# Background-lane order and pacing of the triangular-inverse merge and the delta-rule scan in a hybrid encoder kernel

A Trainium2 kernel in Tile, reviewed for correctness before it was run.

## The reference

~~~python
import math
import jax
import jax.numpy as jnp
from jax import lax
import numpy as np
D_MODEL = 2048
BATCH = 1
SEQ = 512
DEPTH = 2
GRID_W = 64
EPS = 1e-6
A_HEADS = 8
A_DK = 128
A_DV = 128
A_CHUNK = 64
CONV_W = 5
B_HEADS = 8
B_KV_HEADS = 2
B_HD = 128
Q_BLOCK = 128
ROPE_THETA = 10000.0
C_WIDTH = 2048
C_GROUPS = 16
C_CHUNK = 128
A_W = A_HEADS * A_DK
B_W = B_HEADS * B_HD
B_KV_W = B_KV_HEADS * B_HD
IN0_SIZES = (A_W, A_W, A_HEADS * A_DV, A_HEADS * A_DV, 4 * A_HEADS, B_W, B_KV_W, B_KV_W, B_W)
kernel_name = "hybrid_deltanet_gqa_gmlp_encoder"
def rms_norm(x, g):
    xf = x.astype(jnp.float32)
    y = xf * lax.rsqrt(jnp.mean(xf * xf, axis=-1, keepdims=True) + EPS)
    return (y * g.astype(jnp.float32)).astype(x.dtype)
def layer_norm(x, g, b):
    xf = x.astype(jnp.float32)
    mu = jnp.mean(xf, axis=-1, keepdims=True)
    var = jnp.mean(jnp.square(xf - mu), axis=-1, keepdims=True)
    y = (xf - mu) * lax.rsqrt(var + EPS) * g.astype(jnp.float32) + b.astype(jnp.float32)
    return y.astype(x.dtype)
def l2norm(t):
    tf = t.astype(jnp.float32)
    return tf * lax.rsqrt(jnp.sum(tf * tf, axis=-1, keepdims=True) + EPS)
def split_cols(t, sizes):
    offs = []
    acc = 0
    for s in sizes[:-1]:
        acc += s
        offs.append(acc)
    return jnp.split(t, offs, axis=-1)
def centred_dwconv(x, w):
    pad = w.shape[0] // 2
    return lax.conv_general_dilated(
        x, w[:, None, :].astype(x.dtype), window_strides=(1,), padding=[(pad, pad)],
        dimension_numbers=("NWC", "WIO", "NWC"), feature_group_count=x.shape[-1])
def gated_delta_chunked(q, k, v, g, beta):
    f32 = jnp.float32
    bsz, nh, L, dk = q.shape
    dv = v.shape[-1]
    C = A_CHUNK
    n = L // C
    q = (q.astype(f32) * (dk ** -0.5)).reshape(bsz, nh, n, C, dk)
    k = k.astype(f32).reshape(bsz, nh, n, C, dk)
    v = v.astype(f32).reshape(bsz, nh, n, C, dv)
    g = jnp.cumsum(g.astype(f32).reshape(bsz, nh, n, C), axis=-1)
    beta = beta.astype(f32).reshape(bsz, nh, n, C)
    idx = jnp.arange(C)
    incl = idx[:, None] >= idx[None, :]
    strict = idx[:, None] > idx[None, :]
    decay = jnp.exp(jnp.where(incl, g[..., :, None] - g[..., None, :], -jnp.inf))
    k_beta = k * beta[..., None]
    m = jnp.where(strict, jnp.einsum('bhnid,bhnjd->bhnij', k_beta, k) * decay, 0.0)
    eye = jnp.eye(C, dtype=f32)
    t_inv = lax.linalg.triangular_solve(eye + m, jnp.broadcast_to(eye, m.shape),
                                        left_side=True, lower=True, unit_diagonal=True)
    u = jnp.einsum('bhnij,bhnje->bhnie', t_inv, v * beta[..., None])
    w = jnp.einsum('bhnij,bhnjd->bhnid', t_inv, k_beta * jnp.exp(g)[..., None])
    attn = jnp.einsum('bhnid,bhnjd->bhnij', q, k) * decay
    q_dec = q * jnp.exp(g)[..., None]
    k_dec = k * jnp.exp(g[..., -1:] - g)[..., None]
    g_last = jnp.exp(g[..., -1])
    xs = tuple(jnp.moveaxis(t, 2, 0) for t in (q_dec, k_dec, u, w, attn, g_last))
    def step(S, inp):
        q_c, k_c, u_c, w_c, a_c, gl_c = inp
        v_new = u_c - jnp.einsum('bhcd,bhde->bhce', w_c, S)
        o_c = jnp.einsum('bhcd,bhde->bhce', q_c, S) + jnp.einsum('bhij,bhje->bhie', a_c, v_new)
        S = S * gl_c[..., None, None] + jnp.einsum('bhcd,bhce->bhde', k_c, v_new)
        return S, o_c
    S0 = jnp.zeros((bsz, nh, dk, dv), f32)
    _, o = lax.scan(step, S0, xs)
    return jnp.moveaxis(o, 0, 2).reshape(bsz, nh, L, dv)
def mixer_a(aq, ak, av, agate, alog_in, conv_w, a_log, dt_bias, onorm_g):
    bsz, L, _ = aq.shape
    qkv = jax.nn.silu(centred_dwconv(jnp.concatenate([aq, ak, av], axis=-1), conv_w))
    q, k, v = split_cols(qkv, (A_W, A_W, A_HEADS * A_DV))
    q = l2norm(jnp.transpose(q.reshape(bsz, L, A_HEADS, A_DK), (0, 2, 1, 3)))
    k = l2norm(jnp.transpose(k.reshape(bsz, L, A_HEADS, A_DK), (0, 2, 1, 3)))
    v = jnp.transpose(v.reshape(bsz, L, A_HEADS, A_DV), (0, 2, 1, 3))
    a_f, a_b, b_f, b_b = jnp.split(alog_in.astype(jnp.float32), 4, axis=-1)
    def log_decay(a, d):
        gd = -jnp.exp(a_log[d].astype(jnp.float32)) * jax.nn.softplus(a + dt_bias[d].astype(jnp.float32))
        return jnp.transpose(gd, (0, 2, 1))
    def flip(t):
        return jnp.flip(t, axis=2)
    o_f = gated_delta_chunked(q, k, v, log_decay(a_f, 0), jnp.transpose(jax.nn.sigmoid(b_f), (0, 2, 1)))
    o_b = flip(gated_delta_chunked(flip(q), flip(k), flip(v), flip(log_decay(a_b, 1)),
                                   flip(jnp.transpose(jax.nn.sigmoid(b_b), (0, 2, 1)))))
    o = jnp.transpose(o_f + o_b, (0, 2, 1, 3))
    o = rms_norm(o, onorm_g).reshape(bsz, L, A_HEADS * A_DV)
    return (o * jax.nn.silu(agate.astype(jnp.float32))).astype(aq.dtype)
def axial_rope_tables(L):
    rows = L // GRID_W
    t = jnp.arange(rows * GRID_W)
    row = (t // GRID_W).astype(jnp.float32)
    col = (t % GRID_W).astype(jnp.float32)
    n_freq = B_HD // 4
    inv = ROPE_THETA ** (-jnp.arange(n_freq, dtype=jnp.float32) / n_freq)
    ang = jnp.concatenate([row[:, None] * inv, col[:, None] * inv], axis=-1)
    return jnp.cos(ang), jnp.sin(ang)
def apply_axial_rope(x, cos, sin):
    xf = x.astype(jnp.float32)
    nf = B_HD // 4
    half = B_HD // 2
    c = cos[None, :, None, :]
    s = sin[None, :, None, :]
    def rot(xh, cc, ss):
        x1 = xh[..., :nf]
        x2 = xh[..., nf:]
        return jnp.concatenate([x1 * cc - x2 * ss, x2 * cc + x1 * ss], axis=-1)
    out = jnp.concatenate([rot(xf[..., :half], c[..., :nf], s[..., :nf]),
                           rot(xf[..., half:], c[..., nf:], s[..., nf:])], axis=-1)
    return out.astype(x.dtype)
def mixer_b(bq, bk, bv, bgate, qn_g, kn_g):
    bsz, L, _ = bq.shape
    grp = B_HEADS // B_KV_HEADS
    q = rms_norm(bq.reshape(bsz, L, B_HEADS, B_HD), qn_g)
    k = rms_norm(bk.reshape(bsz, L, B_KV_HEADS, B_HD), kn_g)
    v = bv.reshape(bsz, L, B_KV_HEADS, B_HD)
    cos, sin = axial_rope_tables(L)
    q = apply_axial_rope(q, cos, sin)
    k = apply_axial_rope(k, cos, sin)
    q = jnp.moveaxis(q.reshape(bsz, L // Q_BLOCK, Q_BLOCK, B_KV_HEADS, grp, B_HD), 1, 0)
    scale = B_HD ** -0.5
    def attend(qb):
        s = jnp.einsum('bqkgd,bskd->bkgqs', qb, k, preferred_element_type=jnp.float32) * scale
        p = jax.nn.softmax(s, axis=-1)
        return jnp.einsum('bkgqs,bskd->bqkgd', p.astype(v.dtype), v)
    o = lax.map(attend, q)
    o = jnp.moveaxis(o, 0, 1).reshape(bsz, L, B_W)
    return o * jax.nn.silu(bgate)
def hybrid_layer(x, norm_g, w_in, conv_w, a_log, dt_bias, a_onorm_g, qn_g, kn_g, w_out):
    h = rms_norm(x, norm_g)
    aq, ak, av, agate, alog_in, bq, bk, bv, bgate = split_cols(h @ w_in, IN0_SIZES)
    ya = mixer_a(aq, ak, av, agate, alog_in, conv_w, a_log, dt_bias, a_onorm_g)
    yb = mixer_b(bq, bk, bv, bgate, qn_g, kn_g)
    return x + jnp.concatenate([ya, yb.astype(ya.dtype)], axis=-1) @ w_out
def gmlp_layer(x, norm_g, w_in, ln_g, ln_b, w_s, b_s, w_out):
    bsz, L, _ = x.shape
    h = rms_norm(x, norm_g)
    u, v, gate = jnp.split(h @ w_in, 3, axis=-1)
    u = jax.nn.gelu(u, approximate=False)
    v = layer_norm(jax.nn.gelu(v, approximate=False), ln_g, ln_b)
    n = L // C_CHUNK
    cg = C_WIDTH // C_GROUPS
    vc = v.reshape(bsz, n, C_CHUNK, C_GROUPS, cg)
    s = jnp.einsum('gts,bnsgc->bntgc', w_s, vc) + jnp.transpose(b_s)[None, None, :, :, None]
    z = u * s.reshape(bsz, L, C_WIDTH) * jax.nn.silu(gate)
    return x + z @ w_out
def setup_inputs(seed: int = 0) -> dict:
    key = jax.random.key(seed)
    ks = jax.random.split(key, 20)
    ne = (DEPTH + 1) // 2
    no = DEPTH // 2
    f32 = jnp.float32
    def nrm(k, shape, scale):
        return jax.random.normal(k, shape, f32) * scale
    in0 = sum(IN0_SIZES)
    x = nrm(ks[0], (BATCH, SEQ, D_MODEL), 1.0)
    norm0_g = 1.0 + nrm(ks[1], (ne, D_MODEL), 0.02)
    w_in0 = nrm(ks[2], (ne, D_MODEL, in0), D_MODEL ** -0.5)
    conv0_w = nrm(ks[3], (ne, CONV_W, 3 * A_W), CONV_W ** -0.5)
    a_log0 = jnp.log(jax.random.uniform(ks[4], (ne, 2, A_HEADS), f32, 1.0, 16.0))
    dt = jnp.exp(jax.random.uniform(ks[5], (ne, 2, A_HEADS), f32, math.log(1e-3), math.log(1e-1)))
    dt_bias0 = dt + jnp.log(-jnp.expm1(-dt))
    a_onorm_g0 = 1.0 + nrm(ks[6], (ne, A_DV), 0.02)
    b_qnorm_g0 = 1.0 + nrm(ks[7], (ne, B_HD), 0.02)
    b_knorm_g0 = 1.0 + nrm(ks[8], (ne, B_HD), 0.02)
    w_out0 = nrm(ks[9], (ne, A_HEADS * A_DV + B_W, D_MODEL), (A_HEADS * A_DV + B_W) ** -0.5)
    norm1_g = 1.0 + nrm(ks[10], (no, D_MODEL), 0.02)
    w_in1 = nrm(ks[11], (no, D_MODEL, 3 * C_WIDTH), D_MODEL ** -0.5)
    c_ln_g1 = 1.0 + nrm(ks[12], (no, C_WIDTH), 0.02)
    c_ln_b1 = nrm(ks[13], (no, C_WIDTH), 0.02)
    c_ws1 = nrm(ks[14], (no, C_GROUPS, C_CHUNK, C_CHUNK), C_CHUNK ** -0.5)
    c_bs1 = 1.0 + nrm(ks[15], (no, C_GROUPS, C_CHUNK), 0.01)
    w_out1 = nrm(ks[16], (no, C_WIDTH, D_MODEL), C_WIDTH ** -0.5)
    return {"x": x, "norm0_g": norm0_g, "w_in0": w_in0, "conv0_w": conv0_w, "a_log0": a_log0,
            "dt_bias0": dt_bias0, "a_onorm_g0": a_onorm_g0, "b_qnorm_g0": b_qnorm_g0,
            "b_knorm_g0": b_knorm_g0, "w_out0": w_out0, "norm1_g": norm1_g, "w_in1": w_in1,
            "c_ln_g1": c_ln_g1, "c_ln_b1": c_ln_b1, "c_ws1": c_ws1, "c_bs1": c_bs1, "w_out1": w_out1}
def reference(x, norm0_g, w_in0, conv0_w, a_log0, dt_bias0, a_onorm_g0, b_qnorm_g0, b_knorm_g0, w_out0,
              norm1_g, w_in1, c_ln_g1, c_ln_b1, c_ws1, c_bs1, w_out1):
    for layer in range(DEPTH):
        i = layer // 2
        if layer % 2 == 0:
            x = hybrid_layer(x, norm0_g[i], w_in0[i], conv0_w[i], a_log0[i], dt_bias0[i],
                             a_onorm_g0[i], b_qnorm_g0[i], b_knorm_g0[i], w_out0[i])
        else:
            x = gmlp_layer(x, norm1_g[i], w_in1[i], c_ln_g1[i], c_ln_b1[i], c_ws1[i], c_bs1[i], w_out1[i])
    return x
_drawn_inputs = setup_inputs
def setup_inputs(seed=0):
    import zlib
    import numpy as np
    out = dict(_drawn_inputs(seed))
    spreads = {}
    factors = {'norm0_g': 3.696,
     'a_onorm_g0': 5.965,
     'b_qnorm_g0': 8.0,
     'b_knorm_g0': 8.0,
     'norm1_g': 3.789,
     'c_ln_g1': 8.0,
     'c_ln_b1': 8.0,
     'c_bs1': 8.0}
    for name, (base, spread) in spreads.items():
        noise = np.random.default_rng([zlib.crc32(name.encode()), seed]).standard_normal(out[name].shape)
        drawn = base * np.exp(spread * noise) if base else spread * noise
        out[name] = jnp.asarray(drawn.astype(out[name].dtype))
    for name, factor in factors.items():
        out[name] = (out[name] * factor).astype(out[name].dtype)
    return out
~~~

## The kernel before

This version passed the check below.

Parts that the change does not touch are left out, as marked.

~~~python
from contextlib import ExitStack
import concourse.bass as bass
import concourse.tile as tile
from concourse import mybir
from concourse.masks import make_identity
from concourse._compat import with_exitstack
F32 = mybir.dt.float32
F32R = mybir.dt.float32r
AF = mybir.ActivationFunctionType
ALU = mybir.AluOpType
AX = mybir.AxisListType
P = 128
D = 2048
T = 512
NT = T // P
KT = D // P
H = 8
C = 64
NC = T // C
EPS = 1e-6
RSQ = 128.0 ** -0.5
@with_exitstack
def encoder(ctx: ExitStack, tc: tile.TileContext, x, norm0_g, w_in0, conv0_w, a_log0, dt_bias0,
# ... lines 24 to 29 left out
    sb = ctx.enter_context(tc.tile_pool(name="sb", bufs=1))
    ps = ctx.enter_context(tc.tile_pool(name="ps", bufs=1, space=bass.MemoryType.PSUM))
    dr = ctx.enter_context(tc.tile_pool(name="dr", bufs=1, space=bass.MemoryType.DRAM))
# ... lines 33 to 36 left out
    def big(s, shape, dt=F32):
        return sb.tile(shape, dt, tag="big", bufs=8, name=uid(s))
    def m4(s, shape, dt=F32):
        return sb.tile(shape, dt, tag="m4", bufs=6, name=uid(s))
    def st(s, shape, dt=F32):
        return sb.tile(shape, dt, tag="st", bufs=12, name=uid(s))
    def tiny(s, shape):
        return sb.tile(shape, F32, tag="tiny", bufs=8, name=uid(s))
    def acc(s="acc"):
        return ps.tile([P, 512], F32, tag="acc", bufs=4, name=uid(s))
    def aux(s="aux"):
        return ps.tile([P, 512], F32, tag="aux", bufs=2, name=uid(s))
    def chain(s="chain"):
        return ps.tile([P, 512], F32, tag="chain", bufs=2, name=uid(s))
    def cst(s, shape, dt=F32):
        return sb.tile(shape, dt, tag=s, bufs=1, name=s)
    mm = nc.tensor.matmul
    ident = cst("ident", [P, P])
    make_identity(nc, ident)
    nhalf = cst("nhalf", [P, 16])
    nc.gpsimd.memset(nhalf, -0.5)
    ones = cst("ones", [P, P])
    nc.gpsimd.memset(ones, 1.0)
    def rsqrt(o, i):
        nc.gpsimd.tensor_tensor(o, i, nhalf[: i.shape[0], : i.shape[1]], op=ALU.pow)
    def transpose(o, i, k=P):
        nc.tensor.transpose(out=o, in_=i, identity=ident[:k, :k])
    al_d = dr.tile([3, 16, T], F32, name="al_d")
    kv_d = dr.tile([T, 2, 1024], F32, name="kv_d")
    g1_d = dr.tile([2, H, 4, C, C], F32, name="g1_d")
    g2_d = dr.tile([2, H, 4, C, C], F32, name="g2_d")
    u_d = dr.tile([P, 2, C * C], F32, name="u_d")
    e_d = dr.tile([3, P, 1024], F32, name="e_d")
    o_d = dr.tile([2, T, 1024], F32, name="o_d")
    ag_d = dr.tile([T, 1024], F32, name="ag_d")
    bg_d = dr.tile([H, P, T], F32, name="bg_d")
    bq_d = dr.tile([T, 1024], F32, name="bq_d")
    bk_d = dr.tile([T, 256], F32, name="bk_d")
    yb_d = dr.tile([H, P, T], F32, name="yb_d")
    x1_d = dr.tile([T, D], F32, name="x1_d")
    class Lane:
        def __init__(self, width):
            self.todo, self.credit, self.width = [], 0.0, width
        def add(self, gen, par=False):
            self.todo.append([gen, 0, par])
        def active(self):
            n = 1
            while n < min(self.width, len(self.todo)) and self.todo[n][2] and self.todo[n - 1][2]:
                n += 1
            return self.todo[:n]
        def busy(self):
            return any(z[1] <= 1 for z in self.active())
        def run(self, budget, w=1.0):
            for z in self.active():
                z[1] -= w
            self.credit = min(self.credit + budget, 1.0)
            while self.credit > 0:
                z = next((z for z in self.active() if z[1] < 0.35), None)
                if z is None:
                    self.credit = min(self.credit, 0.0)
                    return
                try:
                    c = next(z[0])
                except StopIteration:
                    self.todo.remove(z)
                    continue
                if c < 0:
                    z[1] = -c
                else:
                    self.credit -= c
        def drain(self):
            while self.todo:
                self.run(1.0)
    RATE = 0.42
    RATES = {'V0': 0.44, 'K1': 0.36, 'BG0': 0.44, 'BQ0': 0.46, 'A1': 0.4, 'Q1': 0.38, 'K0': 0.38}
    ST = [1, 4, 6, 9, 11, 14]
    front, back, side = Lane(2), Lane(4), Lane(1)
    done, pend = set(), []
    def spill(dst, src, wait=4, eng=None):
        pend.append([wait, dst, src, eng or nc.sync])
    def stored(key, wait=4):
        pend.append([wait, None, key, None])
    def tick(w=1.0):
        for z in pend:
            z[0] -= w
        while pend and pend[0][0] < 0.35:
            _, dst, src, eng = pend.pop(0)
            if dst is None:
                done.add(src)
            else:
                eng.dma_start(dst, src)
    def sub(w, dve):
        dve *= w
        tick(w)
        if front.busy() and back.busy():
            f = 0.75 if ("scan", 1) in done else 0.35 if len(front.todo) <= 4 else 0.45 if "W" in done else 0.55
            front.run(f * dve, w)
            back.run((1.0 - f) * dve, w)
        else:
            front.run(dve, w)
            back.run(dve, w)
        side.run(1.0, w)
    groups = []
    def group(name, w, c0, n, tr=False):
        groups.append((name, w, c0, n, tr))
    group("A2", wi0, 3776, 352)
    for nm, c0 in (("K0", 1024), ("K1", 1536), ("Q0", 0), ("Q1", 512)):
        group(nm, wi0, c0, 512, True)
    cols_of = {"V0": (2048, 512, True), "V1": (2560, 512, True), "A0": (3072, 352, False), "A1": (3424, 352, False),
               "BQ0": (4128, 512, False), "BQ1": (4640, 512, False), "BKV": (5152, 512, False)}
    ORD = "V0 BQ0 V1 BQ1 BKV A0 A1".split()
    for nm in ORD:
        group(nm, wi0, *cols_of[nm])
    for nm, c0 in (("BG0", 5664), ("BG1", 6176)):
        group(nm, wi0, c0, 512, True)
    for j in range(4):
        group(f"O{j}", wo0, j * 512, 512)
# ... lines 154 to 158 left out
    for j in range(4):
        group(f"R{j}", wo1, j * 512, 512)
    slabs = [(gi, q) for gi in range(len(groups)) for q in range(KT // 2)]
    raws, splits = {}, {}
    LOOK = 2
    def load_raw(qi):
        if qi >= len(slabs) or qi in raws:
            return
        gi, q = slabs[qi]
        _, w, c0, n, _ = groups[gi]
        raw = sb.tile([P, 2, 512], F32, tag="raw", bufs=3, name=uid("raw"))
        nc.sync.dma_start(raw[:, :, :n], w[q * 256:(q + 1) * 256, c0:c0 + n].rearrange("(a p) c -> p a c", p=P))
        raws[qi] = raw
    def split(i):
        if i >= 2 * len(slabs) or i in splits:
            return
        qi, a = divmod(i, 2)
        n = groups[slabs[qi][0]][3]
        raw = raws[qi]
        hi = sb.tile([P, 512], F32R, tag="whi", bufs=LOOK + 1, name=uid("whi"))
        lo = sb.tile([P, 512], F32R, tag="wlo", bufs=LOOK + 1, name=uid("wlo"))
# ... lines 180 to 186 left out
    def warm(func):
        nc.scalar.activation(wrm, nhalf[:, 0:1], func)
    def proj(name, act, evac, first=None, late=None, func=None, tail=None):
        i0 = pos[0]
        nm, _, _, n, tr = groups[i0 // KT]
        assert nm == name, (nm, name)
        banks = [acc() for _ in range(4)]
        half = chain() if tail is not None else None
        rate = RATES.get(name, RATE) if i0 < 14 * KT else 0.45
        def part(i, b):
            last = i == i0 + KT - 1
# ... lines 198 to 206 left out
        def part_(i, b, bank, cs):
# ... lines 208 to 212 left out
            if tr:
                mm(pt, lhsT=hi[:, s], rhs=ah, start=f, stop=False)
                mm(pt, lhsT=hi[:, s], rhs=al, start=False, stop=False)
                mm(pt, lhsT=lo[:, s], rhs=ah, start=False, stop=l)
            else:
                mm(pt, lhsT=ah[:, s], rhs=hi[:, cs], start=f, stop=False)
                mm(pt, lhsT=ah[:, s], rhs=lo[:, cs], start=False, stop=False)
                mm(pt, lhsT=al[:, s], rhs=hi[:, cs], start=False, stop=l)
        tl = LOOK + 1 if tail is not None else 0
        for i in range(i0, i0 + KT - tl):
            for z in range(LOOK + 1 if i else 1):
                split(i + z)
            if late is not None and i == i0 + 10:
# ... lines 226 to 228 left out
            for b in range(4):
                if first is not None and (b == 2 or i == 0 and b == 1):
                    next(first, None)
                part(i, b)
                sub(n / 512, rate)
# ... lines 234 to 251 left out
    for qi in range(2):
        raws[qi] = sb.tile([P, 2, 512], F32, tag="raw", bufs=3, name=uid("raw"))
# ... lines 254 to 276 left out
    def x_turn(k):
        pt = chain("xk") if k % 2 else aux("xk")
        for t in range(NT):
            transpose(pt[:, t * P:(t + 1) * P], xts[t // 2][:, t % 2, k * P:(k + 1) * P])
# ... lines 281 to 287 left out
    def busy_pe(n):
        pt = aux("idle")
        for _ in range(n):
            mm(pt[:, 0:P], lhsT=ones, rhs=ones, start=True, stop=True)
    AHEAD = 2
    busy_pe(5)
# ... lines 294 to 321 left out
    def norm_row():
# ... lines 323 to 327 left out
        for t in range(NT):
            mm(pt[:, t * P:(t + 1) * P], lhsT=ones, rhs=dg[:, t, :], start=True, stop=True)
        nc.scalar.copy(rs0B, pt)
        yield 0.5
# ... lines 332 to 337 left out
    def evac_ag(c0, n):
        def f(t, pt):
# ... lines 340 to 343 left out
            if n > na:
                if not al_ps:
                    al_ps.append(st("al", [P, NT, 64]))
                    nc.gpsimd.memset(al_ps[0], 0.0)
                nc.vector.tensor_scalar(al_ps[0][:, t, :].rearrange("p (g z) -> p g z", g=2)[:, :, 0:16],
# ... lines 349 to 354 left out
    def conv_silu(kind, blk, s, dst):
# ... lines 356 to 365 left out
        if kind == "v":
            nc.scalar.activation(dst, v, AF.Silu)
        else:
            nc.scalar.activation(dst, v.rearrange("p (c e i) -> p c e i", e=2, i=C), AF.Silu)
    def sumsq(src, h, z):
# ... lines 371 to 386 left out
    def force(key):
        n = 0
        while key not in done:
# ... lines 390 to 392 left out
            front.run(1.0)
            back.run(1.0)
            side.run(1.0)
    def until(*keys):
# ... lines 397 to 402 left out
    def conv_gen_(kind, g, b, s):
# ... lines 404 to 408 left out
        kv = kqT[g][:, b].rearrange("p (c e) i -> p c e i", e=4)
        dst = kv[:, :, 1:3, :] if kind == "k" else kv[:, :, 0::3, :]
        yield from conv_silu(kind, (8 if kind == "k" else 0) + h, s, dst)
        if kind == "q":
            yield from sumsq(dst, h, s)
        else:
            flat = kqT[g][:, b].rearrange("p c i -> p (c i)")
            yield from spill_nat(lambda t: flat[:, t * 256 + 64:t * 256 + 192], 0, h)
    def evac_conv(kind, g):
        def f(b, pt):
            s = st("cs", [P, T])
            nc.vector.tensor_mul(s, pt, rs0B)
            front.add(conv_gen(kind, g, b, s), True)
        return f
    def evac_bg(g):
# ... lines 424 to 428 left out
    def kq_chunk(h, c):
        return kqT[h // 4][:, h % 4, 2 * c:2 * c + 2, :].rearrange("p a i -> p (a i)")
    c1S = cst("c1S", [P, NC, H])
    c2S = cst("c2S", [P, NC, H])
    c3S = cst("c3S", [P, NC, H])
    rkS = cst("rkS", [P, NC, H])
    glB = cst("glB", [P, P])
    def batch():
# ... lines 437 to 504 left out
        pg = aux()
        mm(pg[:, 0:P], lhsT=ones, rhs=dg, start=True, stop=True)
        nc.vector.tensor_copy(glB, pg[:, 0:P])
        yield 2.0
        B = 32
# ... lines 510 to 512 left out
        for z, (r0, k0) in enumerate(blks):
# ... lines 514 to 517 left out
            if z < 2:
                nc.gpsimd.affine_select(out=dq, in_=dq, pattern=[[1, B], [-1, B]], compare_op=ALU.is_ge,
                                        fill=-1e30, base=0, channel_multiplier=0)
            dqs.append((dq, row, col))
            yield 1.15
        yield -6
# ... lines 524 to 526 left out
        M = big("M", [P, 4, B, B])
# ... lines 528 to 551 left out
        W = big("W", [P, 4, B, B])
        nc.gpsimd.memset(W[:, 0:2], 0.0)
        nc.gpsimd.affine_select(out=W[:, 0:2], in_=W[:, 0:2], pattern=[[0, 2], [1, B], [-1, B]],
                                compare_op=ALU.not_equal, fill=1.0, base=0, channel_multiplier=0)
        nc.scalar.copy(M[64:128, 3].rearrange("p j i -> p i j"), M[64:128, 2])
        spill(e_d[0, 0:64], M[0:64, 2].rearrange("p a b -> p (a b)"))
        spill(e_d[0, 64:128], M[64:128, 3].rearrange("p a b -> p (a b)"))
        prs = st("pr", [P, 2, 256])
        for j in range(B - 1):
            m, n = B - 1 - j, j + 1
            sj = [P, 2, m, n]
            pr = prs[:, :, 0:m * n].rearrange("p z (a b) -> p z a b", b=n)
            nc.vector.tensor_tensor(pr, M[:, 0:2, j + 1:, j:j + 1].to_broadcast(sj),
                                    W[:, 0:2, j:j + 1, 0:n].to_broadcast(sj), op=ALU.mult)
            nc.vector.tensor_tensor(W[:, 0:2, j + 1:, 0:n], W[:, 0:2, j + 1:, 0:n], pr, op=ALU.subtract)
            yield 0.2 + m * n / 340.0
        f, b = slice(0, 64), slice(64, 128)
        brow = lambda q, z: beta[q, z * B:z * B + B].unsqueeze(2).to_broadcast([64, B, B])
        nc.vector.tensor_tensor(W[b, 1], W[b, 1], brow(b, 1), op=ALU.mult)
        nc.vector.tensor_tensor(W[f, 0], W[f, 0], beta[f, 0:B].unsqueeze(1).to_broadcast([64, B, B]), op=ALU.mult)
        flat = lambda z, r: W[r, z].rearrange("p a b -> p (a b)")
        nc.gpsimd.dma_start(e_d[1, b], flat(0, b))
        done.add("W")
        yield 1.2
        yield -2
        nc.scalar.copy(W[f, 3].rearrange("p j i -> p i j"), W[f, 1])
        nc.scalar.copy(W[b, 3].rearrange("p j i -> p i j"), W[b, 1])
        yield -2
        um = u_d[:, 0, :].rearrange("p (j i) -> p j i", i=C)
        h0, h1 = slice(0, B), slice(B, C)
        nc.gpsimd.dma_start(e_d[1, f], flat(3, f))
        nc.gpsimd.dma_start(e_d[2, f], flat(0, f))
        nc.gpsimd.dma_start(e_d[2, b], flat(3, b))
        eb = big("eb", [P, 8, 512])
        back.add(merge(0, eb, um[f, 0:B, B:C]), True)
        back.add(merge(1, eb, um[b, B:C, 0:B]), True)
        back.add(chunk_a(dqs, blks), True)
        nc.scalar.copy(W[f, 2].rearrange("p j i -> p i j"), W[f, 0])
        nc.vector.tensor_tensor(M[f, 1], W[f, 3], brow(f, 1), op=ALU.mult)
        nc.vector.tensor_tensor(M[b, 0], W[b, 0], brow(b, 0), op=ALU.mult)
        dd = st("dd", [P, 4, 2, C])
        tabs = ((c1, c1S, 1), (eg, c2S, 0), (c3, c3S, 0), (rk, rkS, 0))
        for i, (src, _, _) in enumerate(tabs):
            nc.vector.tensor_copy(dd[:, i], src.unsqueeze(1).to_broadcast([P, 2, C]))
        done.add("dd")
        yield 2.0
        yield -2
        for dst, src in ((um[f, h0, h0], W[f, 2]), (um[f, h1, h1], M[f, 1]), (um[b, h0, h0], M[b, 0]),
                         (um[b, h1, h1], W[b, 1])):
            nc.gpsimd.dma_start(dst, src)
        yield -2
        pt = aux()
        for i in range(4):
            transpose(pt[:, i * P:(i + 1) * P], dd[:, i].rearrange("p a b -> p (a b)"))
        cT = st("cT", [P, 4, P])
        nc.scalar.copy(cT, pt.rearrange("p (i a) -> p i a", i=4))
        yield -2
        for i, (_, dst, sw) in enumerate(tabs):
            cv = cT[:, i].rearrange("p (d e h c) -> p d e c h", d=2, e=2, h=H)
            for hf in range(2):
                e = hf ^ sw
                r = slice(hf * 64, hf * 64 + 64)
                nc.vector.tensor_copy(dst[r, e::2, :], cv[r, 0, e])
                nc.vector.tensor_copy(dst[r, 1 - e::2, :][:, ::-1, :], cv[r, 1, e])
            yield 0.4
        done.add("tabs")
    def chunk_a(dqs, blks):
        B = 32
        f, b = slice(0, 64), slice(64, 128)
        yield from until("G2")
        ua = u_d[:, 1, :].rearrange("p (j i) -> p j i", i=C)
        at = [((slice(k0, k0 + B), slice(r0, r0 + B)), (slice(r0, r0 + B), slice(k0, k0 + B))) for r0, k0 in blks]
        gqs = {}
        def gq_load(z):
            gqs[z] = m4("gq", [P, B, B])
            for d in range(2):
                nc.gpsimd.dma_start(gqs[z][d * 64:d * 64 + 64], g2_d[:, :, :, at[z][d][0], at[z][d][1]].rearrange(
                    "e h c j i -> (e h c) j i"))
        gq_load(0)
        yield from until("dd")
        gq_load(1)
        yield -10
        for z in range(3):
            gq, dq = gqs[z], dqs[z][0]
            nc.vector.tensor_tensor(gq[f], gq[f], dq[f].rearrange("p a b -> p b a"), op=ALU.mult)
            yield 1.15
            nc.vector.tensor_tensor(gq[b], gq[b], dq[b], op=ALU.mult)
            yield 1.15
            if z == 0:
                gq_load(2)
            for d, q in enumerate((f, b)):
                spill(ua[q, at[z][d][0], at[z][d][1]], gq[q])
            if z == 0:
                yield -3
        stored("A2")
        yield from until("A2", "tabs")
        back.add(scan())
        back.add(attention())
        side.add(queries())
    def merge(d, eb, dst):
        yield -6
        for w in (1, 0, 2):
            src = e_d[w, d * 64:d * 64 + 64, :].rearrange("q x -> (q x)").rearrange("(g p i) -> p g i", p=P, i=32)
            nc.gpsimd.dma_start(eb[:, d * 3 + w, :].rearrange("p (g i) -> p g i", i=32), src)
            yield -2
        yield -11
        src = eb[:, d * 3 + 1, :]
        for w in range(2):
            pt = chain("mg")
            for g in range(16):
                gs = slice(g * 32, g * 32 + 32)
                for m in range(4):
                    r = slice(m * 32, m * 32 + 32)
                    mm(pt[r, gs], lhsT=eb[r, d * 3 + 2 * w, gs], rhs=src[r, gs], start=True, stop=True)
                if g % 4 == 3:
                    yield -1
            z = eb[:, 6 + w, :] if d == 0 else eb[:, 3 + w, :]
            nc.scalar.activation(z, pt, AF.Copy, scale=(-1.0 if w else 1.0))
            src = z
            yield -2
        yield -2
        dv = dst.rearrange("(g m) j i -> m j g i", m=4)
        for m in range(4):
            nc.gpsimd.dma_start(dv[m], src[m * 32:m * 32 + 32].rearrange("p (g i) -> p g i", i=32))
        done.add(("T", d))
    def gram(dst, kind):
        for h in range(H):
            yield from until(("k", h), (kind, h))
            kv = kqT[h // 4][:, h % 4].rearrange("p (c e) i -> p c e i", e=4)
            pt = aux("gm")
            for c in range(4):
                for e in range(2):
                    kk = kv[:, c, 1 + e, :]
                    mm(pt[e * C:(e + 1) * C, c * C:(c + 1) * C], lhsT=kk, rhs=kk if kind == "k" else kv[:, c, 3 * e, :],
                       start=True, stop=True)
            s = st("G", [P, 4, C])
            nc.scalar.copy(s, pt[:, 0:256].rearrange("p (c z) -> p c z", c=4))
            for e in range(2):
                spill(dst[e, h].rearrange("c j i -> j c i"), s[e * C:(e + 1) * C])
# ... lines 691 to 697 left out
    def scan():
        S = m4("S", [P, 4, 2, P])
        VD = m4("VD", [P, 4, 2, P])
        nc.gpsimd.memset(VD, 0.0)
        TA = [m4("TA", [P, 2, 4, P]) for _ in range(2)]
        for z in TA:
            nc.gpsimd.memset(z, 0.0)
        uv = u_d.rearrange("(d e h c) w (j i) -> d e c w j h i", d=2, e=2, h=H, i=C)
        steps = [(g, s) for g in range(2) for s in range(NC)]
        slab = {}
        def halves(s):
            pf = s % 2
            return s, NC - 1 - s, slice(pf * 64, pf * 64 + 64), slice(64 - pf * 64, 128 - pf * 64)
        def load(it):
            if it >= len(steps):
                return
            g, s = steps[it]
            cf, cb, rf, rb = halves(s)
            ta = TA[it % 2]
            kv = m4("kv", [P, 2, 512])
            for d, c, r in ((0, cf, rf), (1, cb, rb)):
                for w in range(2):
                    nc.sync.dma_start(ta[r, w, :, r], uv[d, c % 2, c // 2, w][:, g * 4:g * 4 + 4, :])
                nc.sync.dma_start(kv[r], kv_d[c * C:(c + 1) * C, :, g * 512:(g + 1) * 512])
            slab[it] = (ta, kv, st("ob", [P, 4, P]))
        def s1(it, b):
            g, s = steps[it]
            cf, cb, rf, rb = halves(s)
            ta, kv, ob = slab[it]
            h = g * 4 + b
            hs = slice(b * P, (b + 1) * P)
            pt = chain("sc")
            wk = st("wk", [P, 3, P])
            R = wk[:, 0, :]
            if s == 0:
                nc.vector.tensor_scalar(R, kv[:, 1, hs], -1.0, None, ALU.mult)
            else:
                mm(pt[:, 0:128], lhsT=kq_chunk(h, cf), rhs=S[:, b, 0, :], start=True, stop=True)
                mm(pt[:, 128:256], lhsT=kq_chunk(h, cb), rhs=S[:, b, 1, :], start=True, stop=True)
                nc.vector.scalar_tensor_tensor(R[rf], pt[rb, 0:128], c1S[rb, s, h:h + 1], kv[rf, 1, hs],
                                               ALU.mult, ALU.subtract)
                nc.vector.scalar_tensor_tensor(R[rb], pt[rf, 128:256], c1S[rf, s, h:h + 1], kv[rb, 1, hs],
                                               ALU.mult, ALU.subtract)
            return pt, wk
        def s2(it, b, pt, wk):
            g, s = steps[it]
            cf, cb, rf, rb = halves(s)
            ta, kv, ob = slab[it]
            h = g * 4 + b
            mm(pt[:, 256:384], lhsT=ta[:, 0, b, :], rhs=wk[:, 0, :], start=True, stop=True)
            nc.scalar.activation(wk[:, 1, :], pt[:, 256:384], AF.Copy, scale=rkS[:, s, h:h + 1])
            if s < NC - 1:
                vd = VD[:, (s % 2) * 2 + b % 2]
                nc.scalar.activation(vd[rf, 0, :], pt[rf, 256:384], AF.Copy, scale=c3S[rf, s, h:h + 1])
                nc.scalar.activation(vd[rb, 1, :], pt[rb, 256:384], AF.Copy, scale=c3S[rb, s, h:h + 1])
        def s3(it, b, pt, wk):
            g, s = steps[it]
            cf, cb, rf, rb = halves(s)
            ta, kv, ob = slab[it]
            h = g * 4 + b
            hs = slice(b * P, (b + 1) * P)
            vn, oi = wk[:, 1, :], wk[:, 2, :]
            mm(pt[:, 384:512], lhsT=ta[:, 1, b, :], rhs=vn, start=True, stop=True)
            if s < NC - 1:
                vd = VD[:, (s % 2) * 2 + b % 2]
                su = aux("su")
                mm(su[:, 0:256], lhsT=kv[:, 0, hs], rhs=vd.rearrange("p a b -> p (a b)"), start=True, stop=True)
            if s == 0:
                nc.scalar.activation(ob[:, b, :], pt[:, 384:512], AF.Copy, scale=-1.0)
            else:
                nc.scalar.copy(oi, pt[:, 384:512])
            if s < NC - 1:
                if s == 0:
                    nc.scalar.activation(S[:, b], su[:, 0:256].rearrange("p (a b) -> p a b", a=2), AF.Copy, scale=-1.0)
                else:
                    for d, c in ((0, cf), (1, cb)):
                        pi = d * 64 + (c % 2) * 32 + h * 4 + c // 2
                        nc.vector.scalar_tensor_tensor(S[:, b, d, :], S[:, b, d, :], glB[:, pi:pi + 1],
                                                       su[:, d * P:(d + 1) * P], ALU.mult, ALU.subtract)
            if s > 0:
                nc.vector.scalar_tensor_tensor(ob[rf, b, :], pt[rf, 0:128], c2S[rf, s, h:h + 1], oi[rf],
                                               ALU.mult, ALU.subtract)
                nc.vector.scalar_tensor_tensor(ob[rb, b, :], pt[rb, 128:256], c2S[rb, s, h:h + 1], oi[rb],
                                               ALU.mult, ALU.subtract)
            if b == 3:
                for d, c, r in ((0, cf, rf), (1, cb, rb)):
                    spill(o_d[d, c * C:(c + 1) * C, g * 512:(g + 1) * 512],
                                        ob[r].rearrange("p a b -> p (a b)"))
                slab.pop(it)
                load(it + 2)
        yield from until(("T", 0), ("T", 1), "A2", *[("v", h) for h in range(4)])
        load(0)
        load(1)
        yield -15
        prev = None
        for it in range(len(steps)):
            if it == NC:
                s3(*prev)
                prev = None
            if it == NC - 3:
                yield from until(*[("v", h) for h in range(4, H)])
            for b in range(4):
                z = s1(it, b)
                yield -1
                if prev is not None:
                    s3(*prev)
                yield -2
                s2(it, b, *z)
                yield -1
                prev = (it, b, *z)
        s3(*prev)
        stored(("scan", 1))
        yield from until(("scan", 1))
        front.add(ya_out(0), True)
        front.add(ya_out(1), True)
    kTV = [None]
    att = [None]
    gqk = cst("gqk", [P, 2, P])
    nc.gpsimd.dma_start(gqk[:, 0, :], b_qnorm_g0[0:1, :].to_broadcast([P, P]))
    nc.gpsimd.dma_start(gqk[:, 1, :], b_knorm_g0[0:1, :].to_broadcast([P, P]))
    def evac_bq(g):
        def f(t, pt):
            z = st("bq", [P, 512])
            nc.scalar.activation(z, pt, AF.Copy, scale=rs0[:, t:t + 1])
            spill(bq_d[t * P:(t + 1) * P, g * 512:(g + 1) * 512], z)
        return f
    def evac_bkv(t, pt):
        if kTV[0] is None:
            kTV[0] = big("kTV", [P, 4, 1024], F32R)
            att[0] = big("att", [P, 8, NT, P])
        vh = kTV[0][:, 2, t * 256:(t + 1) * 256]
        nc.scalar.activation(vh, pt[:, 256:512], AF.Copy, scale=rs0[:, t:t + 1])
        z = st("bk", [P, 256])
        nc.scalar.activation(z, pt[:, 0:256], AF.Copy, scale=rs0[:, t:t + 1])
        spill(bk_d[t * P:(t + 1) * P, :], z)
        nc.vector.scalar_tensor_tensor(kTV[0][:, 3, t * 256:(t + 1) * 256], pt[:, 256:512], rs0[:, t:t + 1],
                                       vh.bitcast(F32), ALU.mult, ALU.subtract)
    def tables():
        for w in range(2):
            nc.sync.dma_start(att[0][:, 2 * w], cos_t.rearrange("(t p) d -> p t d", p=P))
            nc.sync.dma_start(att[0][:, 2 * w + 1], sin_t.rearrange("(t p) d -> p t d", p=P))
        yield -6
# ... lines 840 to 854 left out
    def load_head(i):
        if i < len(heads):
            nc.sync.dma_start(att[0][:, 4 + i % 2], heads[i][1].rearrange("(t p) d -> p t d", p=P))
    def rope(i):
# ... lines 859 to 861 left out
        t1, t2 = tb[:, 6], tb[:, 7]
        if i + 1 < len(heads):
            yield from until("BQ0" if i < 5 else "BQ1")
            load_head(i + 1)
        r = tiny("r", [P, 2, NT])
# ... lines 867 to 904 left out
    def queries():
        yield from until("keys")
        for h in range(H):
            v = yield from rope(2 + h)
            yield from until(("score", h - 2) if h >= 2 else ("scan", 1))
            qq = m4("qq", [P, 2, T], F32R)
            head_turn(v, qq[:, 0, :], qq[:, 1, :])
# ... lines 912 to 914 left out
    def attention():
        N = H * NT
        items, pts, vals = {}, {}, []
        def score(i):
# ... lines 919 to 924 left out
            sc = chain("at")
            mm(sc, lhsT=qq[:, 0, s], rhs=kh, start=True, stop=False)
            mm(sc, lhsT=qq[:, 0, s], rhs=kl, start=False, stop=False)
            mm(sc, lhsT=qq[:, 1, s], rhs=kh, start=False, stop=True)
            items[i] = sc
            if t == NT - 1:
# ... lines 931 to 942 left out
        def normal(i):
            p, mx = items[i]
            nc.vector.reciprocal(mx[:, 3:4], mx[:, 2:3])
            if i % 2:
                nc.scalar.activation(p, p, AF.Copy, scale=mx[:, 3:4])
            else:
                nc.vector.tensor_scalar(p, p, mx[:, 3:4], None, ALU.mult)
        def turn(i):
# ... lines 951 to 979 left out
        B = 4
        at = {}
        for i in range(N):
            for o, (f, z) in enumerate(stages):
                at.setdefault(B * i + z, []).append((o, f, i))
            if i % 2:
                at.setdefault(B * i + ST[5], []).append((9, value, i // 2))
        n0 = [4 * B * h for h in range(H)]
        for n in range(max(at) + 1):
# ... lines 989 to 996 left out
    def yb_in():
# ... lines 998 to 1012 left out
        for h in range(H):
# ... lines 1014 to 1021 left out
            yield 0.6
            eng = nc.gpsimd if h % 2 else nc.vector
            eng.tensor_tensor(ybT[1][:, h, :], yo[:, h, :], ybT[0][:, h, :].bitcast(F32), op=ALU.subtract)
            done.add(("ybT", h))
# ... lines 1026 to 1070 left out
    for g in range(2):
        kqT[g] = big("kqT", [P, 4, 16, C])
    back.add(batch(), True)
    proj("K0", act0, evac_conv("k", 0))
    proj("K1", act0, evac_conv("k", 1))
    proj("Q0", act0, evac_conv("q", 0))
    proj("Q1", act0, evac_conv("q", 1))
    front.add(gram_q(), True)
    evs = {"V0": evac_conv("v", 0), "V1": evac_conv("v", 1), "A0": evac_ag(0, 352), "A1": evac_ag(352, 352),
           "BQ0": evac_bq(0), "BQ1": evac_bq(1), "BKV": evac_bkv}
    for nm in ORD:
# ... lines 1082 to 1087 left out
        if nm == "BKV":
            front.add(keys(), True)
    proj("BG0", act0, evac_bg(0))
    proj("BG1", act0, evac_bg(1))
# ... lines 1092 to 1101 left out
    def out0_group(j):
        js = slice(j * 512, (j + 1) * 512)
        xr = []
        def load():
            for t in range(NT):
                xr.append(st("xr", [P, 512]))
                nc.sync.dma_start(xr[t], x2[t * P:(t + 1) * P, js])
        def evac(t, pt):
# ... lines 1110 to 1116 left out
    def h1_turn(j, xr):
        yield -2
        for a in range(4):
            k = j * 4 + a
            if k % 8 == 0:
                h1_h.append(big("h1h", [P, 8, T], F32R))
                h1_l.append(big("h1l", [P, 8, T], F32R))
            pt = aux()
            for t in range(NT):
# ... lines 1126 to 1139 left out
    bst = sb.tile([P, 120], F32, tag="taps", bufs=1, name="bst")[:, 0:96].rearrange("p (t j s) -> p t j s", t=NT, j=4)
# ... lines 1141 to 1152 left out
    for j in range(4):
        proj(f"VV{j}", act1, evac_v1(j), func=AF.Gelu if j == 0 else None)
    def layer_norm1():
        lg = [[m4("lg", [P, 1024]) for _ in range(2)] for _ in range(2)]
# ... lines 1157 to 1175 left out
    def gate_evac(sgs):
        def f(t, pt):
            if t % 2 == 0:
                sgs.append(m4("sg1", [P, 2, 512]))
            nc.scalar.activation(sgs[t // 2][:, t % 2, :], pt, AF.Silu, scale=rs1[:, t:t + 1])
        return f
    def u_evac(us):
        def f(t, pt):
            if t % 2 == 0:
                us.append(m4("u1", [P, 2, 512]))
            nc.scalar.activation(us[t // 2][:, t % 2, :], pt, AF.Gelu, scale=rs1[:, t:t + 1])
        return f
    def spatial(j, us, sgs):
# ... lines 1189 to 1225 left out
        for a in range(4):
            g = j * 4 + a
            vh2, vl2 = vhl.pop(a)
            sp = aux("sp")
            mm(sp, lhsT=wh[:, a, :], rhs=vh2, start=True, stop=False)
            mm(sp, lhsT=wh[:, a, :], rhs=vl2, start=False, stop=False)
            mm(sp, lhsT=wl[:, a, :], rhs=vh2, start=False, stop=True)
            for i in range(2):
                z = us[i][:, :, a * P:(a + 1) * P]
# ... lines 1235 to 1243 left out
    def z_split(k):
        if k < 2:
            z = m4("z01", [P, 2, T], F32R)
            zs[k] = z[:, 0, :], z[:, 1, :]
        else:
            i, j = divmod(k - 2, 8)
            if j == 0:
                z_h.append(big("zh", [P, 8, T], F32R))
                z_l.append(big("zl", [P, 8, T], F32R))
            zs[k] = z_h[i][:, j, :], z_l[i][:, j, :]
        hi, lo = zs[k]
# ... lines 1255 to 1263 left out
    for j in range(4):
        sgs, us = [], []
        proj(f"GG{j}", act1, gate_evac(sgs), func=AF.Silu)
        proj(f"UU{j}", act1, u_evac(us), func=AF.Gelu, late=(lambda: (z_split(0), z_split(1))) if j == 3 else None)
        front.add(spatial(j, us, sgs))
    back.add(z_splits())
    def actz(k):
        force(("zs", k))
        return zs[k]
    def out_group(j):
# ... lines 1274 to 1277 left out
        def evac(t, pt):
            nc.vector.tensor_add(xr[t], pt, xr[t])
            if j < 3:
                spill(out2[t * P:(t + 1) * P, js], xr[t])
            else:
                nc.sync.dma_start(out2[t * P:(t + 1) * P, js], xr[t])
        def tail(t, pt, c):
            z = xr[t][:, c:c + 256]
            nc.vector.tensor_add(z, pt, z)
            eng = nc.scalar if c else nc.sync
            eng.dma_start(out2[t * P:(t + 1) * P, j * 512 + c:j * 512 + c + 256], z)
        proj(f"R{j}", actz, evac, tail=tail if j == 3 else None)
    for j in range(4):
        out_group(j)
_INS = ["x", "norm0_g", "w_in0", "conv0_w", "a_log0", "dt_bias0", "a_onorm_g0", "b_qnorm_g0", "b_knorm_g0",
        "w_out0", "norm1_g", "w_in1", "c_ln_g1", "c_ln_b1", "c_ws1", "c_bs1", "w_out1"]
_OUTS = [((1, 512, 2048), "float32")]
# ... lines 1295 to 1304 left out
def kernel(**inputs):
# ... lines 1306 to 1309 left out
    from concourse.bass_utils import run_bass_kernel_spmd as _run
    nc = _bacc.Bacc("TRN2", target_bir_lowering=False, num_devices=1)
    arrays, args = {}, []
    cos, sin = _rope_tables()
    for name, a in [(n, inputs[n]) for n in _INS] + [("cos_t", cos), ("sin_t", sin)]:
        a = _np.ascontiguousarray(a)
        arrays[f"in_{name}_dram"] = a
        args.append(nc.dram_tensor(f"in_{name}_dram", a.shape, _mybir.dt.from_np(a.dtype), kind="ExternalInput").ap())
    for i, (shape, dtype) in enumerate(_OUTS):
        dt = _mybir.dt.from_np(_np.dtype(dtype))
        args.append(nc.dram_tensor(f"out_{i}_dram", shape, dt, kind="ExternalOutput").ap())
# ... lines 1321 to 1327 left out
~~~

## The change

The change shortens the path from the block inverse to the start of the recurrent scan. `Lane.add` gains a way to queue a generator at the head, and the two `merge` generators use it, so their loads of `e_d` go out ahead of the diagonal-block stores of `batch`. Several pacing waits are retuned: the merge loads start earlier, the diagonal stores later, the scan begins sooner after its first loads. The first and last steps of each scan half drop a wait that guards state work those steps do not have.

~~~diff
--- before.py
+++ after.py
@@ -76,10 +76,10 @@
     x1_d = dr.tile([T, D], F32, name="x1_d")
     class Lane:
         def __init__(self, width):
             self.todo, self.credit, self.width = [], 0.0, width
-        def add(self, gen, par=False):
-            self.todo.append([gen, 0, par])
+        def add(self, gen, par=False, first=False):
+            self.todo.insert(0 if first else len(self.todo), [gen, 0, par])
         def active(self):
             n = 1
             while n < min(self.width, len(self.todo)) and self.todo[n][2] and self.todo[n - 1][2]:
                 n += 1
@@ -582,10 +582,10 @@
         nc.gpsimd.dma_start(e_d[1, f], flat(3, f))
         nc.gpsimd.dma_start(e_d[2, f], flat(0, f))
         nc.gpsimd.dma_start(e_d[2, b], flat(3, b))
         eb = big("eb", [P, 8, 512])
-        back.add(merge(0, eb, um[f, 0:B, B:C]), True)
-        back.add(merge(1, eb, um[b, B:C, 0:B]), True)
+        back.add(merge(0, eb, um[f, 0:B, B:C]), True, True)
+        back.add(merge(1, eb, um[b, B:C, 0:B]), True, True)
         back.add(chunk_a(dqs, blks), True)
         nc.scalar.copy(W[f, 2].rearrange("p j i -> p i j"), W[f, 0])
         nc.vector.tensor_tensor(M[f, 1], W[f, 3], brow(f, 1), op=ALU.mult)
         nc.vector.tensor_tensor(M[b, 0], W[b, 0], brow(b, 0), op=ALU.mult)
@@ -594,9 +594,9 @@
         for i, (src, _, _) in enumerate(tabs):
             nc.vector.tensor_copy(dd[:, i], src.unsqueeze(1).to_broadcast([P, 2, C]))
         done.add("dd")
         yield 2.0
-        yield -2
+        yield -8
         for dst, src in ((um[f, h0, h0], W[f, 2]), (um[f, h1, h1], M[f, 1]), (um[b, h0, h0], M[b, 0]),
                          (um[b, h1, h1], W[b, 1])):
             nc.gpsimd.dma_start(dst, src)
         yield -2
@@ -648,14 +648,14 @@
         back.add(scan())
         back.add(attention())
         side.add(queries())
     def merge(d, eb, dst):
-        yield -6
+        yield -4
         for w in (1, 0, 2):
             src = e_d[w, d * 64:d * 64 + 64, :].rearrange("q x -> (q x)").rearrange("(g p i) -> p g i", p=P, i=32)
             nc.gpsimd.dma_start(eb[:, d * 3 + w, :].rearrange("p (g i) -> p g i", i=32), src)
             yield -2
-        yield -11
+        yield -14
         src = eb[:, d * 3 + 1, :]
         for w in range(2):
             pt = chain("mg")
             for g in range(16):
@@ -787,9 +787,9 @@
                 load(it + 2)
         yield from until(("T", 0), ("T", 1), "A2", *[("v", h) for h in range(4)])
         load(0)
         load(1)
-        yield -15
+        yield -12
         prev = None
         for it in range(len(steps)):
             if it == NC:
                 s3(*prev)
@@ -800,11 +800,12 @@
                 z = s1(it, b)
                 yield -1
                 if prev is not None:
                     s3(*prev)
-                yield -2
+                yield -1 if steps[it][1] == 0 else -2
                 s2(it, b, *z)
-                yield -1
+                if steps[it][1] < NC - 1:
+                    yield -1
                 prev = (it, b, *z)
         s3(*prev)
         stored(("scan", 1))
         yield from until(("scan", 1))
~~~

## The check

The check is the build for the chip, then a run in the instruction-level simulator with its race detector on. The run must end, and the outputs must be finite and agree with the reference within bounds. The ways it can end:

A. it passes
B. a data race: two accesses to the same memory (SBUF, PSUM or DRAM) that nothing orders, a PSUM bank conflict among them
C. a semaphore race: a wait that different increments can meet, or an increment or clear that is not ordered with a wait and can change what the wait sees
D. deadlock or hang: instructions wait on each other for ever, whether the build finds the cycle, the simulator stops, or the run times out
E. NaN or inf turns up in an output or on the way
F. wrong values: finite, but they differ from the reference by more than the check allows
G. a read of memory that was never written or still holds another tile's data, or an access out of bounds
H. the build refuses the kernel: no space, an operand or instruction that the hardware rules do not allow, or a check of the builder such as low-precision accumulation
I. the chip stops the program with an error

## The review, before the run

Every edit changes the order in which Python generators emit instructions. No operand, shape, dtype or tile size changes. The risks are a consumer emitted before its producer, and a tag whose live tiles no longer fit.

**Lane mechanics.** `batch` inserts into `todo` while it is running. `active()` returns a slice, so no iteration is disturbed. `todo.remove(z)` compares generator objects first and removes the right entry. Assuming the hidden lines put no other entry in this lane, `[batch]` becomes `[merge1, merge0, batch, chunk_a]`. All are `par`, and `Lane(4)` keeps all four active. `scan` and `attention` are not `par`, so they still start only from the head.

**merge inputs.** `e_d[1, b]`, `e_d[1, f]` and both `e_d[2]` stores are emitted before the merges are added. `e_d[0]` goes through `spill`, issued before the 31-step substitution loop. That loop costs about 22 credits, many times the spill wait of 4. Cutting `yield -6` to `-4` therefore cannot put the load before its store.

**merge internals.** d=0 uses eb rows 0, 1, 2 and writes 6, 7. d=1 uses 3, 4, 5 and writes 3, then 4, each after its last matmul read. Exchanging the two merges is harmless. Each holds one `chain` bank at a time and there are two.

**u_d and the tables.** `scan` is added only after `until("A2", "tabs")`. The four diagonal stores precede `done.add("tabs")`, so the longer `yield -8` cannot let the scan overtake them. The off-diagonal blocks are guarded by `("T", 0)` and `("T", 1)`.

**Scan pacing.** `yield -1 if ... else -2` parses as one conditional value. The order s1, s3(prev), s2 is unchanged. At most two `sc` tiles are live. At `it == NC`, s3 follows s2 with no pause, but tracked dependencies order it. VD and TA still alternate with an even NC. m4 holds S, VD, two TA and two kv, exactly six, and `queries` waits for `("scan", 1)` before its first `qq`.

**Least trusted place: the `big` slot for `eb`.** The visible code suggests four slots for the projection activations in hi and lo form (their allocation is hidden). Two more go to kqT, plus M and W, which makes all eight. `eb` is then the ninth and needs M or W released. Their last readers are the diagonal stores.

Previously, once the 2.0 credit debt was repaid, `batch` waited 2 and the merges 6, so the stores came first. Now the merges wait 4 and load at 4, 6 and 8. `batch` waits 8 and comes after them in the list. The first write of `eb` is thus emitted before the stores that free its slot, all on the gpsimd queue.

With strict program order per queue this would be a deadlock. The scheduler holds first writes within a tag to code order, and other ready work may pass a blocked instruction. The stores need only W and M, contain no first write, and do not depend on `eb`.

The stores also stay well before the merge output DMAs, which wait another 14 and then about 14 units of matmul and copy pacing. Even coarse overlap tracking on `u_d` would not close a cycle. The cost is at most a stall.

**Later effects.** The scan saves about 16 pacing units plus 3 at its start, so `ya_out`, `queries` and `attention` move earlier against BG0 and BG1. Their m4, st and big demands are partly hidden. A slot cycle there is possible, but nothing visible shows one.

**Races and numerics.** There are no manual semaphores, and on-chip and DRAM tiles are dependency-tracked. Bank sharing between TensorE and the readers, which the Trainium skill page on PSUM calls an error, is serialised as before. The arithmetic is identical.

Chances: A 0.77, B 0.02, C 0.01, D 0.13, E 0.01, F 0.02, G 0.02, H 0.02, I 0.00.

Forecast: A

## The result

The version deadlocked.

~~~text
DeadlockException: Deadlock detected!
Tile eb_476_2916 (needed by I-2985, InstDMACopy from kernel.py::655) is waiting for a slot of tag 'big' of pool 'sb' (bufs=8); all of that tag's slots are held by M_322_1882, W_380_2259, hTh_1_88, hTh_2_89, hTl_3_90, hTl_4_91, kqT_102_609, kqT_103_610.
Tile whi_517_3183 (needed by I-3185, InstTensorCopy from kernel.py::180) is waiting for a slot of tag 'whi' of pool 'sb' (bufs=3); all of that tag's slots are held by whi_505_3067, whi_507_3100, whi_513_3129.
If the tiles on a line above must be live at the same time, raise bufs= for their tag or give some of them another tag.
  line 1322, in kernel: with _tile.TileContext(nc) as tc:
~~~

## The repair

A later version passed the same check. Against the failing version:

~~~diff
--- before.py
+++ after.py
@@ -576,42 +576,41 @@
         yield -2
         nc.scalar.copy(W[f, 3].rearrange("p j i -> p i j"), W[f, 1])
         nc.scalar.copy(W[b, 3].rearrange("p j i -> p i j"), W[b, 1])
         yield -2
         um = u_d[:, 0, :].rearrange("p (j i) -> p j i", i=C)
         h0, h1 = slice(0, B), slice(B, C)
         nc.gpsimd.dma_start(e_d[1, f], flat(3, f))
         nc.gpsimd.dma_start(e_d[2, f], flat(0, f))
         nc.gpsimd.dma_start(e_d[2, b], flat(3, b))
-        eb = big("eb", [P, 8, 512])
-        back.add(merge(0, eb, um[f, 0:B, B:C]), True, True)
-        back.add(merge(1, eb, um[b, B:C, 0:B]), True, True)
+        fl = lambda t, z, q: t[:, z].rearrange("p a b -> p (a b)")[:, q * 512:q * 512 + 512]
+        back.add(merge(0, (fl(M, 2, 0), fl(M, 2, 1), fl(M, 3, 0)), um[f, 0:B, B:C]), True, True)
+        back.add(merge(1, (fl(W, 0, 0), fl(W, 0, 1), fl(W, 3, 0)), um[b, B:C, 0:B]), True, True)
         back.add(chunk_a(dqs, blks), True)
         nc.scalar.copy(W[f, 2].rearrange("p j i -> p i j"), W[f, 0])
         nc.vector.tensor_tensor(M[f, 1], W[f, 3], brow(f, 1), op=ALU.mult)
         nc.vector.tensor_tensor(M[b, 0], W[b, 0], brow(b, 0), op=ALU.mult)
         dd = st("dd", [P, 4, 2, C])
         tabs = ((c1, c1S, 1), (eg, c2S, 0), (c3, c3S, 0), (rk, rkS, 0))
         for i, (src, _, _) in enumerate(tabs):
             nc.vector.tensor_copy(dd[:, i], src.unsqueeze(1).to_broadcast([P, 2, C]))
         done.add("dd")
         yield 2.0
-        yield -8
-        for dst, src in ((um[f, h0, h0], W[f, 2]), (um[f, h1, h1], M[f, 1]), (um[b, h0, h0], M[b, 0]),
-                         (um[b, h1, h1], W[b, 1])):
-            nc.gpsimd.dma_start(dst, src)
         yield -2
         pt = aux()
         for i in range(4):
             transpose(pt[:, i * P:(i + 1) * P], dd[:, i].rearrange("p a b -> p (a b)"))
         cT = st("cT", [P, 4, P])
         nc.scalar.copy(cT, pt.rearrange("p (i a) -> p i a", i=4))
-        yield -2
+        yield -3
+        for dst, src in ((um[f, h0, h0], W[f, 2]), (um[f, h1, h1], M[f, 1]), (um[b, h0, h0], M[b, 0]),
+                         (um[b, h1, h1], W[b, 1])):
+            nc.gpsimd.dma_start(dst, src)
         for i, (_, dst, sw) in enumerate(tabs):
             cv = cT[:, i].rearrange("p (d e h c) -> p d e c h", d=2, e=2, h=H)
             for hf in range(2):
                 e = hf ^ sw
                 r = slice(hf * 64, hf * 64 + 64)
                 nc.vector.tensor_copy(dst[r, e::2, :], cv[r, 0, e])
                 nc.vector.tensor_copy(dst[r, 1 - e::2, :][:, ::-1, :], cv[r, 1, e])
             yield 0.4
         done.add("tabs")
@@ -646,32 +645,32 @@
         stored("A2")
         yield from until("A2", "tabs")
         back.add(scan())
         back.add(attention())
         side.add(queries())
     def merge(d, eb, dst):
         yield -4
         for w in (1, 0, 2):
             src = e_d[w, d * 64:d * 64 + 64, :].rearrange("q x -> (q x)").rearrange("(g p i) -> p g i", p=P, i=32)
-            nc.gpsimd.dma_start(eb[:, d * 3 + w, :].rearrange("p (g i) -> p g i", i=32), src)
+            nc.gpsimd.dma_start(eb[w].rearrange("p (g i) -> p g i", i=32), src)
             yield -2
         yield -14
-        src = eb[:, d * 3 + 1, :]
+        src = eb[1]
         for w in range(2):
             pt = chain("mg")
             for g in range(16):
                 gs = slice(g * 32, g * 32 + 32)
                 for m in range(4):
                     r = slice(m * 32, m * 32 + 32)
-                    mm(pt[r, gs], lhsT=eb[r, d * 3 + 2 * w, gs], rhs=src[r, gs], start=True, stop=True)
+                    mm(pt[r, gs], lhsT=eb[2 * w][r, gs], rhs=src[r, gs], start=True, stop=True)
                 if g % 4 == 3:
                     yield -1
-            z = eb[:, 6 + w, :] if d == 0 else eb[:, 3 + w, :]
+            z = eb[w]
             nc.scalar.activation(z, pt, AF.Copy, scale=(-1.0 if w else 1.0))
             src = z
             yield -2
         yield -2
         dv = dst.rearrange("(g m) j i -> m j g i", m=4)
         for m in range(4):
             nc.gpsimd.dma_start(dv[m], src[m * 32:m * 32 + 32].rearrange("p (g i) -> p g i", i=32))
         done.add(("T", d))
     def gram(dst, kind):
~~~

## Which parts matter

Each of these was run through the same check:

- the repair without its part at lines 598 to 601 (from `yield -8`) of the failing version: passed the check
- only the part of the repair at lines 598 to 601 (from `yield -8`) of the failing version: produced NaN or inf ("NonfiniteError: u_d_78 has 8192 nan elements, 50%")
- only the part of the repair at lines 655 to 658 (from `nc.gpsimd.dma_start(eb[:, d * 3 + w, :].rearrange("p (g i) -> p g i", `) of the failing version: was refused by the build ("AssertionError: in_.size() = 65536, out.size() = 4096 in_.shape = (128, 16, 32), out.shape = (8, 16, 32) /   line 233, in proj: sub(n / 512, rate) /   line 134, in sub: back.run((1.0 - f) * dve, w)")
- only the part of the repair at lines 665 to 668 (from `mm(pt[r, gs], lhsT=eb[r, d * 3 + 2 * w, gs], rhs=src[r, gs], start=Tru`) of the failing version: was refused by the build ("IndexError: slice (Some(0), Some(32), None) for dimension 0 is out of range [0, 8] for [8, 512] /   line 233, in proj: sub(n / 512, rate) /   line 137, in sub: back.run(dve, w)")
- the repair without its part at lines 585 to 587 (from `eb = big("eb", [P, 8, 512])`) of the failing version: was refused by the build ("AssertionError: in_.size() = 65536, out.size() = 4096 in_.shape = (128, 16, 32), out.shape = (8, 16, 32) /   line 233, in proj: sub(n / 512, rate) /   line 134, in sub: back.run((1.0 - f) * dve, w)")
- the repair without its part at lines 608 to 608 (from `yield -2`) of the failing version: produced NaN or inf ("NonfiniteError: u_d_78 has 8192 nan elements, 50%")

## Why

**The fault.** `eb = big("eb", [P, 8, 512])` is a ninth tile of a tag with `bufs=8`. The message lists the eight holders: four `hTh`/`hTl` tiles, two `kqT` tiles, `M` and `W`. The `hTh`/`hTl` tiles appear to be the activations that projections still to come need, and `kqT` is read by `scan` through `kq_chunk`. At this point in the code that leaves `M` or `W` to make room.

In the visible code the last readers of `M` and `W` are the four diagonal stores in `batch`, which read `W[f, 2]`, `M[f, 1]`, `M[b, 0]` and `W[b, 1]`.

**Order in the failing version.**
- `batch` yields 2.0, which drives the credit to at most -1.
- At the next positive credit the merges run first, because they sit at the head. Each yields -4, and `batch` then yields -8.
- After about 4 units a merge emits its first load into `eb` at line 655. This is the waiter.
- After about 8 units `batch` emits the diagonal stores. They must finish before `M` and `W` are released.

So the waiter stands before the work that frees its holders. `eb` waits for `M` or `W`, and those wait for stores that come later in code. Both are `nc.gpsimd.dma_start`.

In the version before, `batch` waited 2 and the merges 6, so the stores came first, and that version passed. By these waits `yield -8` alone reverses the order (8 against 6). `yield -4` widens the gap, and the insertion at the head decides who goes first when several generators are ready.

The exception is raised as the `TileContext` at line 1322 is left, where scheduling happens. The stores had therefore been traced, while `M` and `W` were still held. With the stores deleted (the run of the part at 598–601 alone) the version no longer deadlocked.

**What the repair does.** The parts at lines 585–587, 655–658 and 665–668 remove the allocation. The merges work in `M[:, 2]`, `M[:, 3]`, `W[:, 0]` and `W[:, 3]`. Each region's earlier readers come earlier in code, and the diagonal stores read other regions. No ninth `big` tile is requested there, so this is a cure, not a silenced check. These parts depend on one another: each of the three fragment runs involving them was refused by the build on a shape or index.

Moving the stores (lines 598–601 and 608) is not what cures. The repair without its part at 598–601 keeps `yield -8` and the old stores after the loads, as well as the moved ones, and passes. Late stores are harmless once `eb` is gone.

Those two parts do form a pair. Applying the deletion without the re-insertion leaves the diagonal blocks unwritten. A `scan` load of `u_d` covers 64 × 4 × 64 = 16384 elements, and two of four 32 × 32 blocks per head are half of that. That matches "8192 nan elements, 50%".

The head insertion, `-4`, `-14` and all `scan` pacing edits remain in the passing version, so none of them is a fault by itself.

A smaller repair to try is `yield -8` set back to `yield -2`, which by the waits puts the stores at about 2 and the first load at about 4 (not run).

**Not settled.** The message does not say why the stores could not pass the blocked load; the shared gpsimd issue order is the likely reason. Nor does it show how the stall reaches `whi_517`. Lines 180–186 are left out; part of `split` may sit behind the blocked load on the same engine.

## On a chip

The build stops while scheduling, so no program reaches the chip. If the same circular wait were coded by hand with semaphores it would hang: the Trainium skill's page "Debugging Trainium Hangs" names an unsatisfiable set of dependencies as a cause of kernel hangs.

## The review in hindsight

The review named the cause and chose another letter. It counted the nine `big` tiles, named the diagonal stores as the last readers of `M` and `W`, and worked out that the first write of `eb` now comes before them. It even wrote "With strict program order per queue this would be a deadlock."

The step that went wrong is the next one: "other ready work may pass a blocked instruction. The stores need only W and M, contain no first write, and do not depend on `eb`." That the stores need no data from `eb` is true of the visible code. That they would therefore be scheduled past the blocked load was assumed. "May pass" is a permission, not a promise, and the pass forecast needed a promise.

The code gave grounds to doubt it. The loads and the stores are both `nc.gpsimd.dma_start`, with the load first. The version before had the stores at 2 and the loads at 6, so the version known to pass did not rely on overtaking at this place. With the full tag counted and the releasing reads placed after the waiting write on the same engine, "The cost is at most a stall" should have been the minority case if that engine issues in the written order (as in a `tc.manual_schedule` region), not a 0.77 to 0.13 favourite for passing.

Its judgement that the other pacing edits were safe is borne out: they all remain in the repaired version that passes.

## What to carry to other kernels

When an edit changes only waits or queue order, list the tags that run full and place the first write of each extra tile against the last reads of the tiles it must replace. If the write now precedes those reads in code on the same engine, and that engine issues in the written order (as in a `tc.manual_schedule` region), expect a slot deadlock; do not count on the scheduler to move the reads ahead there. Reusing dead regions of tiles that are already live removes the slot demand, and here the late stores then did no harm.
